# A change to a kernel

A Trainium2 kernel in raw Bass. Each change is traced through the code before it is run; then its result is given, and at the end why.

## The inputs

From the reference program:

~~~python
D_MODEL = 1024
BATCH = 1
SEQ = 512
DEPTH = 2
N_MIXERS = 4
F32 = jnp.float32
ROPE_THETA = 10000.0
DEEPNORM_ALPHA = (2.0 * DEPTH) ** 0.25
DEEPNORM_BETA = (8.0 * DEPTH) ** -0.25
LN_EPS = 1e-5
NEG_INF = -1e30
D_FF = ((8 * D_MODEL + 3 * 256 - 1) // (3 * 256)) * 256
RWKV_HEAD_DIM = 64
RWKV_HEADS = D_MODEL // RWKV_HEAD_DIM
RWKV_LORA_DECAY = 64
RWKV_LORA_ICLR = 64
RWKV_LORA_GATE = 128
RWKV_GN_EPS = 64e-5
GDN_HEAD_DIM = 128
GDN_HEADS = D_MODEL // GDN_HEAD_DIM
GDN_CONV = 4
GDN_CHUNK = 64
GDN_QKV = 3 * GDN_HEADS * GDN_HEAD_DIM
GDN_PROJ = 4 * GDN_HEADS * GDN_HEAD_DIM + 2 * GDN_HEADS
DIFF_HEADS = 8
DIFF_HEAD_DIM = D_MODEL // (2 * DIFF_HEADS)
ATTN_Q_BLOCK = 128
SWA_HEAD_DIM = 64
SWA_Q_HEADS = D_MODEL // SWA_HEAD_DIM
SWA_KV_HEADS = SWA_Q_HEADS // 8
SWA_WINDOW = 128
SWA_QKV = (SWA_Q_HEADS + 2 * SWA_KV_HEADS) * SWA_HEAD_DIM
N_MIXERS_2 = 2
SSD_D_INNER = 2 * D_MODEL
SSD_HEAD_DIM = 64
SSD_N_HEADS = SSD_D_INNER // SSD_HEAD_DIM
SSD_N_GROUPS = 4
def setup_inputs(seed=0):
    out = dict(first_inputs(seed))
    for name, value in second_inputs(seed + 1).items():
        if name != "x":
            out[name + "_2"] = value
    return out
def setup_inputs(seed=0):
    import zlib
    import numpy as np
    out = dict(_drawn_inputs(seed))
    spreads = {}
    factors = {'rwkv_w1': 5.496,
     'rwkv_w2': 5.271,
     'rwkv_a0': 3.896,
     'rwkv_gn_g': 6.497,
     'rwkv_gn_b': 7.539,
     'gdn_norm_g': 6.526,
     'ssd_conv_b_2': 3.652,
     'ssd_d_2': 8.0,
     'ssd_norm_w_2': 4.989,
     'moe_b_router_group_2': 8.0,
     'moe_b_router_expert_2': 8.0}
    for name, (base, spread) in spreads.items():
        noise = np.random.default_rng([zlib.crc32(name.encode()), seed]).standard_normal(out[name].shape)
        drawn = base * np.exp(spread * noise) if base else spread * noise
        out[name] = jnp.asarray(drawn.astype(out[name].dtype))
    for name, factor in factors.items():
        out[name] = (out[name] * factor).astype(out[name].dtype)
    return out
~~~

## The kernel

This version passes the check below. Parts that the changes do not touch are left out, as marked.

~~~python
import concourse.bass as bass
import numpy as np
from concourse import mybir
from concourse.alu_op_type import AluOpType as ALU
from contextlib import ExitStack
F32 = mybir.dt.float32
I32 = mybir.dt.int32
U32 = mybir.dt.uint32
ACT = mybir.ActivationFunctionType
AX = mybir.AxisListType
P = 128
T = 512
# ... lines 13 to 15 left out
BANK = 512
LAYERS = 2
# ... lines 18 to 32 left out
    def sb(self, name, shape, dt=F32):
        return self.stack.enter_context(self.nc.sbuf_tensor(f"{self.name}_{name}", shape, dt))
    def ps(self, name, shape, dt=F32):
        return self.stack.enter_context(self.nc.psum_tensor(f"{self.name}_{name}", shape, dt))
    def sem(self, name):
        s = self.stack.enter_context(self.nc.semaphore(f"{self.name}_{name}"))
        self.sems.append(s)
        return s
# ... lines 41 to 57 left out
        self.tile, self.sem, self.pieces, self.total = tile, sem, pieces, 0
# ... lines 59 to 67 left out
    def __init__(self, k, st, ring, shape, space=None):
# ... lines 69 to 72 left out
        self.first = k.ahead.view([P] + shape)
# ... lines 74 to 96 left out
    def __init__(self, eng, sem, start=0):
        self.eng, self.sem, self.n = eng, sem, start
# ... lines 99 to 102 left out
def accumulate(nc, out, pairs):
    for i, (lhsT, rhs) in enumerate(pairs):
        last = nc.tensor.matmul(out, lhsT, rhs, start=(i == 0), stop=(i == len(pairs) - 1))
    return last
def keep_busy(nc, k, out, n):
    for _ in range(n):
        nc.tensor.matmul(out, k.ident[:, :], k.causal[:, 1, :], start=True, stop=True)
# ... lines 110 to 115 left out
    def __init__(self, nc, k, st, ada_w, ada_b, ga_dram, chunks, sums, per=4):
        self.nc, self.k, self.ga_dram, self.chunks, self.sums = nc, k, ga_dram, chunks, sums
        self.half = self.CW // 2
        self.w = [ada_w[l].rearrange("(k p) n -> p k n", p=P) for l in range(LAYERS)]
        self.b = ada_b
        self.per, self.parts = per, DK // per
        self.ring = st.sb("ada_ring", [P, 2, per, self.CW])
        self.acc, self.bias, self.row = st.sb("ada_acc", [P, self.CW]), st.sb("ada_bias", [P, self.CW]), st.sb("ada_row", [1, self.CW])
# ... lines 124 to 128 left out
        self.rows = 0
# ... lines 130 to 202 left out
    ps = st.ps("ada_sums", [P, BANK])
# ... lines 204 to 206 left out
    parts = (slice(0, HALF), slice(HALF, DK))
    scale, shift = turn
    with Stage(nc, "const") as st:
        rows = [st.sb(f"rows{i}", [P, P]) for i in range(len(tables))]
        sig = st.sb("sig", [P, DK])
        w, acc = st.sb("ada_w", [P, N, DK, CW]), st.sb("ada_acc", [P, N, CW])
        turned, xt, sums = st.ps("turned", [P, len(tables), BANK]), st.ps("xt", [P, 2, BANK]), st.ps("sums", [P, 2, BANK])
        loaded = [st.sem(f"loaded{i}") for i in range(len(tables))]
        w_in = [[st.sem(f"w_in{n}_{half}") for half in range(2)] for n in range(N)]
        ready, turned_done = st.sem("pool_step"), st.sem("turned_done")
# ... lines 217 to 376 left out
        self.nc, self.k, self.ga, self.g, self.b, self.turn, self.out, self.at = nc, k, ga, g, b, turn, out, at
# ... lines 378 to 380 left out
        self.var_done, self.root_done, self.inv_done, self.scaled_done = (st.sem("var_done"), st.sem("root_done"), st.sem("inv_done"),
                                                                          st.sem("scaled_done"))
        self.first_done, self.second_done, self.turned = st.sem("first_half_done"), st.sem("second_half_done"), st.sem("turned")
        self.taken_a, self.taken_d, self.cols_done = st.sem("taken_by_act"), st.sem("taken_by_dve"), st.sem("cols_done")
        self.stored, self.pool_step = st.sem("stored"), st.sem("pool_step")
# ... lines 386 to 390 left out
        scale, shift = self.turn
# ... lines 392 to 399 left out
    def vector_tile(self, step, tt, ys, ready=None, ps=None):
# ... lines 401 to 444 left out
        step = Chain(pool, self.pool_step)
# ... lines 446 to 480 left out
def project_norm_stage(nc, k, name, h, n_k, w, ga_row, ln_g, ln_b, turn, out, at, ahead=True, follow=False):
    RING, PER = 4, 2
# ... lines 483 to 561 left out
    def __init__(self, nc, k, st, name, width, fold=None):
        self.nc, self.k, self.width = nc, k, width
        self.fold = fold if fold is not None else (lambda ap: ap)
        self.ps = st.ps("seven", [P, self.BANKS, BANK])
# ... lines 566 to 568 left out
        self.c11_done, self.c12_done, self.c21_done, self.c22_done = (st.sem(f"{n}_done") for n in ("c11", "c12", "c21", "c22"))
# ... lines 570 to 610 left out
    def first(self, act, n):
        act.wait_ge(self.made, 7 * n + 1)
        if n >= 2:
            act.wait_ge(self.u2_done, n - 1)
        act.activation(self.p1[:, n % 2, :], self.bank(n, self.P1), ACT.Copy).then_inc(self.p1_done, 1)
# ... lines 616 to 680 left out
        for half in range(2):
# ... lines 682 to 720 left out
            both, act_out = st.sb("both", [P, 2, 2, T]), st.sb("act_out", [P, 2, T])
# ... lines 722 to 795 left out
    W = 4 * P
# ... lines 797 to 881 left out
def rwkv_stages(nc, k, p, x, ga_row, ln_g, ln_b, gn_g_row, gn_b_row, turn, out, ada_args):
    with Stage(nc, "rwkv") as outer:
# ... lines 884 to 904 left out
            ps = st.ps("ps", [P, BANKS, BANK])
# ... lines 906 to 1082 left out
        with Stage(nc, "rwkv_rec") as st:
            ITEMS, GR, LEVELS, HB = NC * 4, 4, 7, P // 2
            W = 4 * HB
            N, PHASES = ITEMS // 2, 7
# ... lines 1087 to 1102 left out
            A, B, C_, D_ = range(4)
# ... lines 1104 to 1126 left out
            def item(i, q):
                return 2 * (i - 1) + q // PHASES, q % PHASES
            def parts(n):
                g = n % GR
                return [(side, pair, 2 * g + pair, slice(64 * side, 64 * side + 64)) for pair in range(2) for side in range(2)]
# ... lines 1132 to 1350 left out
                    def take_turned(c):
                        act.wait_ge(s["turn_made"], c + 1)
                        for half in range(2):
                            last = act.activation(bh[:, half * 4:half * 4 + 4, chunk(c)],
                                                  ps[:, A + half, :].rearrange("p (d t) -> p d t", d=4), ACT.Copy)
                        last.then_inc(s["turn_taken"], 1)
# ... lines 1357 to 1488 left out
                                dve.sem_inc(s["s_taken"], 1)
# ... lines 1490 to 1551 left out
def transpose_stage(nc, k, name, jobs):
    with Stage(nc, name) as st:
        ps = st.ps("ps", [P, 4, BANK])
        made, taken_a, taken_d = st.sem("made"), st.sem("taken_by_act"), st.sem("taken_by_dve")
        with nc.Block() as block:
            @block.tensor
            def _(pe):
                for n, (srcs, _) in enumerate(jobs):
                    if n >= 4:
                        pe.wait_ge((taken_a, taken_d)[n % 2], (n - 4) // 2 + 1)
                    for q in range(4):
                        last = nc.tensor.transpose(ps[:, n % 4, q * P:(q + 1) * P], srcs[q], k.ident[:, :])
                    last.then_inc(made, 1)
            @block.scalar
            def _(act):
                for n in range(0, len(jobs), 2):
                    act.wait_ge(made, n + 1)
                    act.activation(jobs[n][1], ps[:, n % 4, :].rearrange("p (a t) -> p a t", a=4), ACT.Copy).then_inc(taken_a, 1)
            @block.vector
            def _(dve):
                for n in range(1, len(jobs), 2):
                    dve.wait_ge(made, n + 1)
                    nc.vector.tensor_copy(jobs[n][1], ps[:, n % 4, :].rearrange("p (a t) -> p a t", a=4)).then_inc(taken_d, 1)
def gdn_stages(nc, k, a, ga_row, ln_g, ln_b, turn, out):
    H, HW = GDN_HEADS, P
    w_in = a["gdn_w_in"][0]
    with Stage(nc, "gdn") as outer:
# ... lines 1579 to 1583 left out
        with Stage(nc, "gdn_proj") as st:
            CW, RING, BANKS = 256, 2, 5
# ... lines 1586 to 1595 left out
            ps, norm = st.ps("ps", [P, BANKS, BANK]), st.ps("norm", [P, 2, BANK])
# ... lines 1597 to 1663 left out
                            nc.tensor.matmul(norm[:, n % 2, :], k.ones[:, :], sq[:, n % 2, :], start=True, stop=True).then_inc(s["norm_done"], 1)
# ... lines 1665 to 1762 left out
        with Stage(nc, "gdn_rec") as st:
            ITEMS, LEVELS, HB, PHASES = NC * 2, 7, P // 2, 7
            N, W = ITEMS // 2, 4 * HB
            A, B, C_, D_ = range(4)
            at = st.sb("at", [P, ITEMS, 4, P])
# ... lines 1768 to 1788 left out
            def item(i, q):
                return 2 * (i - 1) + q // PHASES, q % PHASES
            with nc.Block() as block:
# ... lines 1792 to 1796 left out
                def _(pool):
# ... lines 1798 to 1800 left out
                    for i in range(N):
                        for lv in range(LEVELS - 1):
                            for h in range(2):
# ... lines 1804 to 1814 left out
                                if lv == 1:
                                    part = at[:, 2 * i + h, :, :]
                                    nc.gpsimd.tensor_tensor(part, part, k.causal[:, 1:2, :].to_broadcast([P, 4, P]), ALU.mult).then_inc(s["at_masked"], 1)
                @block.tensor
                def _(pe):
                    spare = px[:, 0, W:W + P]
# ... lines 1821 to 1941 left out
                def _(act):
# ... lines 1943 to 1945 left out
                    def take_turned(c):
                        act.wait_ge(s["turn_made"], c + 1)
                        for half in range(2):
                            last = act.activation(yt[:, half * 4:half * 4 + 4, chunk(c)], ps[:, A + half, :, :], ACT.Copy)
                        last.then_inc(s["turn_taken"], 1)
# ... lines 1951 to 2117 left out
SSD_HEADS, SSD_GROUPS, SSD_INNER = 32, 4, 2048
SSD_EPS = 1e-5
B_NORM_W = CONV * QKV_TILES
def ssd_stages(nc, k, a, ln_g, ln_b, turn, out):
    H, G, E, N, HP = SSD_HEADS, SSD_GROUPS, SSD_HEADS // SSD_GROUPS, P, 64
# ... lines 2123 to 2125 left out
    taps, bias = k.colc, k.colc[:, CONV * SSD_TILES:5 * SSD_TILES]
    with Stage(nc, "ssd") as outer:
        z = outer.sb("z", [P, TT, SSD_INNER])
        with Stage(nc, "ssd_mix") as mix:
            feat, xdt, bt = mix.sb("feat", [P, N_FEAT, T]), mix.sb("xdt", [P, TT, SSD_INNER]), mix.sb("bt", [P, TT, G * N])
            dt, da, cs, e_cs, e_rest, e_last = (mix.sb(n, [P, TT, H]) for n in ("dt", "da", "cs", "e_cs", "e_rest", "e_last"))
            with Stage(nc, "ssd_proj") as st:
                CW, RING, BANKS = 256, 2, 5
                first = SSD_INNER
# ... lines 2135 to 2144 left out
                ps, turned = st.ps("ps", [P, BANKS, BANK]), st.ps("turned", [P, 2, BANK])
# ... lines 2146 to 2149 left out
                rows = lambda r: r[:, :].rearrange("p (a h) -> p a h", a=1).to_broadcast([P, TT, H])
                with nc.Block() as block:
# ... lines 2152 to 2249 left out
                    def _(dve):
# ... lines 2251 to 2254 left out
                        for half in range(2):
                            part = slice(half * 64, (half + 1) * 64)
                            nc.vector.tensor_copy(d_col[part, 0:X_TILES], by_head[part, :, half]).then_inc(s["d_done"], 1)
# ... lines 2258 to 2263 left out
                        nc.vector.scalar_tensor_tensor(da[:, :, :], dt[:, :, :], -1.0, rows(alog_row), ALU.mult, ALU.mult).then_inc(s["da_done"], 1)
# ... lines 2265 to 2278 left out
                        for g_ in range(N_FEAT):
                            convolution(g_)
                            if g_ == 1:
# ... lines 2282 to 2284 left out
                                nc.vector.tensor_tensor(e_rest[:, :, :], e_last[:, :, :], cs[:, :, :], ALU.subtract).then_inc(s["arg_done"], 1)
# ... lines 2286 to 2292 left out
            with Stage(nc, "ssd_scan") as st:
                ITEMS, LAG = NC * G, 5
# ... lines 2295 to 2304 left out
                item = lambda n: (n // G, n % G, n % 2)
                with nc.Block() as block:
# ... lines 2307 to 2319 left out
                    def _(pe):
# ... lines 2321 to 2347 left out
                        for n in range(ITEMS):
# ... lines 2349 to 2352 left out
                            for q in range(4):
                                nc.tensor.matmul(y[:, b, q * P:(q + 1) * P], feat[:, g * 4 + q, t], k.ident[:, :], start=(q == 0), stop=False,
                                                 skip_group_check=True)
# ... lines 2356 to 2382 left out
                    def _(act):
                        def decays(n):
# ... lines 2385 to 2394 left out
                            act.activation(dec[:, b, :, :], dec[:, b, :, :], ACT.Exp, scale=-1.0).then_inc(s["exp_done"], 1)
                        def turned(n):
                            c, g, _ = item(n)
                            act.wait_ge(s["tp_made"], n + 1)
                            for q in range(4):
                                last = act.activation(z[:, c, g * GW + q * P:g * GW + (q + 1) * P], tp[:, q, :], ACT.Copy,
                                                      scale=k.colb[:, B_NORM_W + g * 4 + q:B_NORM_W + g * 4 + q + 1])
# ... lines 2402 to 2417 left out
                    def _(dve):
                        step = Chain(dve, s["dve_step"])
                        def mask(c):
# ... lines 2421 to 2448 left out
                        for n in range(ITEMS):
# ... lines 2450 to 2463 left out
                            dve.wait_ge(s["exp_done"], n + 1)
# ... lines 2465 to 2479 left out
ATT_HEADS, ATT_GROUPS, ATT_HD = 8, 3, 64
ROPE_HALF = 8
ROPE_THETA = 500000.0
STRIDE = 4
NEG = -1e30
def attention_stages(nc, k, a, ln_g, ln_b, turn, out):
    R, G, H = STRIDE, ATT_GROUPS, ATT_HEADS
    HB = H * ATT_HD
    w_qkv = a["attn_w_qkv_2"][0]
    with Stage(nc, "att") as outer:
        kqt = outer.sb("kqt", [P, G, 2, 4, R, P])
        v = outer.sb("v", [P, R, G, HB])
        ot = outer.sb("ot", [P, 4, T])
        with Stage(nc, "att_tok") as tk:
            qk = tk.sb("qk", [P, R, G, 2, HB])
            cos, sin = tk.sb("cos", [P, R, ROPE_HALF]), tk.sb("sin", [P, R, ROPE_HALF])
            with Stage(nc, "att_proj") as st:
                RING, CB, CW = 2, 3 * G, SevenTokens.CW
                PIECES = CB * HB // CW
                space = kqt[:, :, :, :, :, :].rearrange("p g w q r n -> p (g w q r n)")
                ring = Pieces(k, st, RING, [DK, CW], space)
                at = RING * DK * CW
                to = at + 2 * 4 * DK // 2 * P
                seven = SevenTokens(nc, k, st, space[:, at:to].rearrange("p (m s k n) -> p m s k n", m=2, s=4, k=DK // 2),
                                    space[:, to:to + DK * T].rearrange("p (k r n) -> p k r n", k=DK, r=R))
                t1, t2 = st.sb("t1", [P, 2, R, H, ROPE_HALF]), st.sb("t2", [P, 2, R, H, ROPE_HALF])
# ... lines 2506 to 2511 stand in the diff
                C3 = float(np.float32(TWO_PI - C1 - C2))
                ROUND = 12582912.0
                LIM = 3.1415925
                def quarter(n):
                    b, c0 = n // 2, n % 2 * CW
                    tile = v[:, :, b // 3, :] if b % 3 == 2 else qk[:, :, b // 3, b % 3, :]
                    return lambda i, j: tile[:, i:R:2, c0 + j * P:c0 + (j + 1) * P]
                with nc.Block() as block:
                    @block.sync
                    def _(sp):
                        sp.dma_start(pos_i[:, :], a["positions_2"][0].rearrange("(j r) -> j r", r=R)).then_inc(pos_in, 16)
                        for n in range(PIECES):
# ... lines 2524 to 2531 stand in the diff
                            ring.wait(pool, n)
                            seven.sums(pool, n, ring[n])
                        pool.wait_ge(seven.sums_done, 4 * PIECES)
                    @block.tensor
                    def _(pe):
                        for n in range(PIECES):
                            ring.wait(pe, n)
                            if n == 0:
                                pe.wait_ge(seven.x_done, 2)
                            seven.products(pe, n, seven.operands(n, ring[n]))
                    @block.scalar
                    def _(act):
                        seven.by_stride(act)
                        for n in range(PIECES):
                            seven.first(act, n)
                            seven.corner(act, n, quarter(n))
# ... lines 2548 to 2552 left out
                    def _(dve):
                        step = Chain(dve, dstep)
                        def tables():
# ... lines 2556 to 2560 left out
                            step(nc.vector.tensor_tensor(ang[:, :, :], pos[:, :].unsqueeze(2).to_broadcast([P, R, ROPE_HALF]),
                                                         freq[:, :].rearrange("p (a i) -> p a i", a=1).to_broadcast([P, R, ROPE_HALF]), ALU.mult))
# ... lines 2563 to 2572 left out
                        def rotate(b):
                            dve.wait_ge(seven.c11_done, 2 * b + 2)
                            dve.wait_ge(seven.c12_done, 2 * b + 2)
                            dve.wait_ge(tables_done, 2)
                            x = qk[:, :, b // 3, b % 3, :].rearrange("p r (h d) -> p r h d", h=H)
                            xa, xb = x[:, :, :, 0:ROPE_HALF], x[:, :, :, ROPE_HALF:2 * ROPE_HALF]
                            rows = lambda t_: t_[:, :, :].unsqueeze(2).to_broadcast([P, R, H, ROPE_HALF])
                            step(nc.vector.tensor_tensor(t1[:, 0], xa, rows(cos), ALU.mult))
                            step(nc.vector.tensor_tensor(t1[:, 1], xb, rows(sin), ALU.mult))
                            step(nc.vector.tensor_tensor(t2[:, 0], xb, rows(cos), ALU.mult))
                            step(nc.vector.tensor_tensor(t2[:, 1], xa, rows(sin), ALU.mult))
                            step(nc.vector.tensor_tensor(xa, t1[:, 0], t1[:, 1], ALU.subtract))
                            step(nc.vector.tensor_tensor(xb, t2[:, 0], t2[:, 1], ALU.add))
                        seven.once(dve)
                        for n in range(PIECES):
                            seven.combine(dve, n, quarter(n))
                            if n == 0:
# ... lines 2590 to 2732 stand in the diff
ASSIGN = 2 * T
FIRST = 32
MORE = ASSIGN // SLOTS
MAX_BLOCKS = FIRST + MORE
ROUNDS = T // SLOTS
def moe_stages(nc, k, a, l, turn, out):
    E, HID, HK = MOE_EXPERTS, MOE_HIDDEN, MOE_HIDDEN // P
    x_rows, y_rows = k.x_rows[l], k.y_rows[l]
    with Stage(nc, f"moe{l}") as outer:
        gates = outer.sb("gates", [P, TT, 2])
        xi, yi = outer.sb("xi", [P, TT, 2], U32), outer.sb("yi", [P, TT, 2], U32)
# ... lines 2744 to 2753 left out
        with Stage(nc, f"route{l}") as st:
# ... lines 2755 to 2762 left out
            big = st.sb("big", [P, TT, MOE_GROUPS, MOE_PER])
# ... lines 2764 to 2777 left out
            with nc.Block() as block:
# ... lines 2779 to 2784 left out
                def _(pe):
# ... lines 2786 to 2792 left out
                    accumulate(nc, pct[:, :], [(k.ones[:, :], m[:, q, :]) for q in range(TT)]).then_inc(s["counted"], 1)
                @block.scalar
                def _(act):
                    act.wait_ge(s["exp_asked"], 1)
                    act.activation(eg[:, :, :], eg[:, :, :], ACT.Exp).then_inc(s["exp_done"], 1)
                    act.wait_ge(s["exp_asked"], 2)
                    act.activation(ew[:, :], ew[:, :], ACT.Exp).then_inc(s["exp_done"], 1)
                @block.gpsimd
                def _(pool):
                    nc.gpsimd.iota(io[:, :], pattern=[[1, E]], base=0, channel_multiplier=0, allow_small_or_imprecise_dtypes=True).then_inc(s["iota_done"], 1)
                    nc.gpsimd.iota(iom[:, :], pattern=[[1, MOE_PER]], base=-64, channel_multiplier=0, allow_small_or_imprecise_dtypes=True).then_inc(s["iota_done"], 1)
# ... lines 2804 to 2810 left out
                def _(dve):
# ... lines 2812 to 2828 left out
                    dve.sem_inc(s["exp_asked"], 1)
# ... lines 2830 to 2837 left out
                    dve.sem_inc(s["exp_asked"], 1)
# ... lines 2839 to 2844 left out
                    dve.wait_ge(s["exp_done"], 2)
# ... lines 2846 to 2867 left out
                    dve.sem_inc(s["rows_done"], 1)
# ... lines 2869 to 2898 left out
        with Stage(nc, f"experts{l}") as st:
            HALF = D // 2
# ... lines 2901 to 2907 left out
                              st.ps("py", [P, 2, HALF]))
# ... lines 2909 to 2914 left out
            with nc.Block() as block:
                @block.sync
                def _(sp):
                    more = pairs_after_first(sp)
                    def load(i, b, first=False):
# ... lines 2920 to 2923 left out
                        for half in range(2):
                            sp.dma_start(xg[half * SLOTS:(half + 1) * SLOTS, b, :],
                                         x_rows[bass.ds(r0, SLOTS), half * HALF:(half + 1) * HALF]).then_inc(x_in[b], 16)
# ... lines 2927 to 3063 left out
def program(nc, a, out):
    ga_dram = nc.dram_tensor("ga_rows", (LAYERS, 2, D), F32).ap()
    x_rows = [nc.dram_tensor(f"x_rows{l}", (ASSIGN + 2 * SLOTS, D), F32).ap() for l in range(LAYERS)]
    y_rows = [nc.dram_tensor(f"y_rows{l}", (MAX_BLOCKS * SLOTS, D), F32).ap() for l in range(LAYERS)]
    r8 = lambda v: v.rearrange("(t p) -> t p", p=P)
    with Stage(nc, "kept") as kept, ExitStack() as stack:
        sb = lambda name, shape, dt=F32: stack.enter_context(nc.sbuf_tensor(name, shape, dt))
        k = Kept()
        k.x_rows, k.y_rows = x_rows, y_rows
        k.x = sb("x_tok", [P, TT, D])
        k.ut = sb("ut", [P, DK, T + 1])
        k.ident, k.ones, k.per_head = sb("ident", [P, P]), sb("ones", [P, P]), sb("per_head", [P, P])
# ... lines 3076 to 3082 left out
        rows = lambda w: w.rearrange("(k p) n -> p k n", p=P)[:, 0:2, :]
# ... lines 3084 to 3118 left out
        self.w, self.b, self.sem, self.a = tile[:, 0:DK, :], tile[:, DK, :], sem, a
# ... lines 3120 to 3135 left out
    for name, value in inputs.items():
# ... lines 3137 to 3145 left out
~~~

## The check

Each version is built for the chip and then run in the instruction-level simulator with its race detector on. The run must end, and the outputs must be finite and agree with the reference within bounds. A version can fail by a data race, a semaphore race, a deadlock, NaN or inf, wrong values, a read of memory that it has not written, or a refusal by the build. The simulator fills memory that was never written with NaN and refuses most reads of bytes that still belong to an earlier tile.

## Change 1, to the kernel above

~~~diff
--- before.py
+++ after.py
@@ -2506,6 +2506,8 @@
                 pos_i, pos = st.sb("pos_i", [P, R], I32), st.sb("pos", [P, R])
                 freq, ang, turns = st.sb("freq", [P, ROPE_HALF]), st.sb("ang", [P, R, ROPE_HALF]), st.sb("turns", [P, R, ROPE_HALF])
                 pos_in, dstep, ready, tables_done = st.sem("pos_in"), st.sem("dve_step"), st.sem("ready"), st.sem("tables_done")
+                v_out, v_back = st.sem("v_out"), st.sem("v_back")
+                spare = k.x_rows[LAYERS - 1][0:T, 0:HB]
                 TWO_PI = 2 * np.pi
                 C1 = float(np.float32(6.28125))
                 C2 = float(np.float32(np.round((TWO_PI - C1) * 2 ** 21) / 2 ** 21))
@@ -2524,8 +2526,16 @@
                             if ring.reused(n) is not None:
                                 sp.wait_ge(seven.made, 7 * (ring.reused(n) + 1))
                             ring.load(sp, n, w_qkv[:, n * CW:(n + 1) * CW].rearrange("(k p) n -> p k n", p=P))
+                            if n == 9:
+                                for done in (seven.c11_done, seven.c12_done, seven.c21_done, seven.c22_done):
+                                    sp.wait_ge(done, 6)
+                                sp.dma_start(spare.rearrange("(n r) c -> n r c", r=R), v[:, :, 0, :]).then_inc(v_out, 16)
+                            if n == 12:
+                                sp.wait_ge(v_out, 16)
+                                sp.dma_start(v[:, :, 0, :], spare.rearrange("(t p) c -> p t c", p=P)).then_inc(v_back, 16)
                         k.ahead.next(sp)
                         sp.wait_ge(pos_in, 16)
+                        sp.wait_ge(v_back, 16)
                     @block.gpsimd
                     def _(pool):
                         for n in range(PIECES):
@@ -2590,143 +2600,229 @@
                                 tables()
                             if n % 2 and n // 2 % 3 != 2:
                                 rotate(n // 2)
-            transpose_stage(nc, k, "att_turn", [([qk[:, r, g, w, q * P:(q + 1) * P] for q in range(4)], kqt[:, g, w, :, r, :])
+            transpose_stage(nc, k, "att_turn", [([qk[:, r, g, w, q * P:(q + 1) * P] for q in range(4)],
+                                                    kqt[:, g, w, :, :, :].rearrange("p q r n -> p q (r n)")[:, :, r:T:R] if g == 0 else
+                                                    kqt[:, g, w, :, r, :])
                                                 for g in range(G) for w in range(2) for r in range(R)])
         with Stage(nc, "att_core") as st:
-            KEYS = T + 2 * P
-            m0, m12 = st.sb("m0", [P, R, R, P]), st.sb("m12", [P, 2, P])
+            DEEP, PER, HALVES = 3, 8, 2
+            NP = H // 2
+            ITEMS = PER * NP
+            LAG = 13
+            W = 2 * P
+            SCALE = ATT_HD ** -0.5
+            mask = st.sb("mask", [P, 3, HALVES, W])
             apart = st.sb("apart", [P, P], I32)
-            DEEP = 3
-            s_ = st.sb("s", [P, DEEP, KEYS])
-            pr = st.sb("pr", [P, DEEP, KEYS])
-            pt = st.sb("pt", [P, 2, 6, P])
-            top, ntop, l, rl = (st.sb(n, [P, DEEP]) for n in ("top", "ntop", "l", "rl"))
-            psc = st.ps("psc", [P, 2, 2, BANK])
+            s_ = st.sb("s", [P, DEEP, HALVES, W])
+            pr = st.sb("pr", [P, 2, PER, HALVES, W])
+            pt = st.sb("pt", [P, 2, 4, P])
+            stat, rows = st.sb("stat", [P, 2, R, 64]), st.sb("rows", [P, T])
+            ntop, fac = st.sb("ntop", [P, DEEP, HALVES]), st.sb("fac", [P, 2, 2, R, 2])
+            big, part, whole = st.sb("big", [P, 2, R, 2]), st.sb("part", [P, 2, 2, R, 2]), st.sb("whole", [P, 2, 2, R, 2])
+            psc = st.ps("psc", [P, DEEP, HALVES, W])
             pst = st.ps("pst", [P, 2, BANK])
             pso = st.ps("pso", [P, 2, BANK])
-            names = ("pool_step", "apart_done", "bits_done", "masks_done", "s_made", "s_taken", "max_done", "exp_done", "inv_done", "norm_done",
-                     "t_made", "t_taken", "o_made", "o_taken", "dve_step")
+            pss = st.ps("pss", [P, BANK])
+            names = ("pool_step", "apart_done", "bits_done", "masks_done", "s_made", "s_taken", "max_done", "exp_done", "norm_done",
+                     "t_made", "t_taken", "o_made", "o_taken", "dve_step", "stat_clear", "stat_turned", "rows_taken", "stat_back",
+                     "part_asked", "part_done", "fac_done")
             s = {n: st.sem(n) for n in names}
-            ITEMS = R * H
-            SCALE = ATT_HD ** -0.5
+            def item(n):
+                hp, j = n // PER, n % PER
+                return hp, j // 4, j % 4 // 2 * 2, j % 2
+            def sums_of(hp, kind, i0, hh, which):
+                c = kind * 32 + hh * 2 + which
+                return stat[:, hp % 2, i0:i0 + 2, c:c + 1]
+            whole_tile = lambda w, q: kqt[:, 0, w, q, :, :].rearrange("p r n -> p (r n)")
             with nc.Block() as block:
                 @block.gpsimd
                 def _(pool):
                     step = Chain(pool, s["pool_step"])
+                    step(nc.gpsimd.memset(mask[:, :, :, :], 0.0))
                     nc.gpsimd.iota(apart[:, :], pattern=[[-1, P]], base=T, channel_multiplier=1).then_inc(s["apart_done"], 1)
-                    step(nc.gpsimd.memset(m0[:, :, :, :], 0.0))
-                    for base, sign in ((0, 1), (P, -1)):
-                        step(nc.gpsimd.affine_select(out=m0[:, :, :, :], in_=m0[:, :, :, :], compare_op=ALU.is_ge, fill=NEG, base=base,
-                                                     pattern=[[sign, R], [-sign, R], [-4 * sign, P]], channel_multiplier=4 * sign))
-                    step(nc.gpsimd.memset(m12[:, 0, :], 0.0))
+                    step(nc.gpsimd.affine_select(out=mask[:, 0, 0, :], in_=mask[:, 0, 0, :], compare_op=ALU.is_ge, fill=NEG, base=0,
+                                                 pattern=[[-1, W]], channel_multiplier=1))
+                    band = mask[:, :, :, :].rearrange("p a h n -> p (a h) n")[:, 1:4, :]
+                    for base, sign in ((P, 1), (0, -1)):
+                        step(nc.gpsimd.affine_select(out=band, in_=band, compare_op=ALU.is_ge, fill=NEG, base=base,
+                                                     pattern=[[0, 3], [-sign, W]], channel_multiplier=sign))
                     pool.wait_ge(s["bits_done"], 1)
-                    for w in range(2):
-                        step(nc.gpsimd.affine_select(out=m12[:, w, :], in_=m12[:, w, :], compare_op=ALU.is_ge, fill=NEG, base=0,
-                                                     pattern=[[-1, P]], channel_multiplier=1))
+                    past = mask[:, 2, :, :].rearrange("p h (g n) -> p (h g) n", g=2)
+                    step(nc.gpsimd.affine_select(out=past, in_=past, compare_op=ALU.is_ge, fill=NEG, base=0,
+                                                 pattern=[[0, 4], [-1, P]], channel_multiplier=1))
                     pool.sem_inc(s["masks_done"], 1)
                     for n in range(ITEMS):
-                        b = n % DEEP
-                        pool.wait_ge(s["inv_done"], n + 1)
-                        nc.gpsimd.tensor_scalar(pr[:, b, :], pr[:, b, :], rl[:, b:b + 1], None, ALU.mult).then_inc(s["norm_done"], 1)
+                        hp, kind, i0, hh = item(n)
+                        pool.wait_ge(s["fac_done"], hp + 1)
+                        for a in range(HALVES):
+                            half = pr[:, hp % 2, n % PER, a, :]
+                            last = nc.gpsimd.tensor_scalar(half, half, fac[:, hp % 2, kind, i0 + a, hh:hh + 1], None, ALU.mult)
+                        last.then_inc(s["norm_done"], 1)
                 @block.tensor
                 def _(pe):
                     def scores(n):
-                        r, h, b = n // H, n % H, n % 2
-                        f, q = slice(64 * (h % 2), 64 * (h % 2) + 64), h // 2
+                        hp, kind, i0, hh = item(n)
+                        f = slice(64 * hh, 64 * hh + 64)
+                        if n >= DEEP:
+                            pe.wait_ge(s["s_taken"], n - DEEP + 1)
+                        for a in range(HALVES):
+                            i = i0 + a
+                            if kind == 0:
+                                k0 = max(i - 1, 0) * P
+                                last = nc.tensor.matmul(psc[:, n % DEEP, a, :], whole_tile(0, hp)[f, i * P:(i + 1) * P],
+                                                        whole_tile(1, hp)[f, k0:k0 + W], start=True, stop=True)
+                            else:
+                                for g in (1, 2):
+                                    last = nc.tensor.matmul(psc[:, n % DEEP, a, (g - 1) * P:g * P], kqt[f, g, 0, hp, i, :],
+                                                            kqt[f, g, 1, hp, i, :], start=True, stop=True)
+                        last.then_inc(s["s_made"], 1)
+                    def turn_stats(hp):
+                        pe.wait_ge(s["stat_clear"], 1)
+                        pe.wait_ge(s["exp_done"], PER * (hp + 1))
+                        if hp:
+                            pe.wait_ge(s["fac_done"], hp)
+                        for i in range(R):
+                            last = nc.tensor.matmul(pss[0:36, i * P:(i + 1) * P], stat[:, hp % 2, i, 0:36], k.ident[:, :], start=True, stop=True)
+                        last.then_inc(s["stat_turned"], 1)
+                    def turn_back(hp):
+                        pe.wait_ge(s["rows_taken"], 2 * (hp + 1))
+                        for i in range(R):
+                            nc.tensor.matmul(pss[:, 16 + 4 * i:20 + 4 * i], rows[0:4, i:T:R], k.ident[0:4, 0:4], start=True, stop=True)
+                            last = nc.tensor.matmul(pss[:, 4 * i:4 * i + 4], rows[32:36, i * P:(i + 1) * P], k.ident[32:36, 32:36],
+                                                    start=True, stop=True)
+                        last.then_inc(s["stat_back"], 1)
+                    def turn_probs(n):
+                        hp = n // PER
+                        pe.wait_ge(s["norm_done"], n + 1)
                         if n >= 2:
-                            pe.wait_ge(s["s_taken"], n - 1)
-                        nc.tensor.matmul(psc[:, b, 0, :], kqt[f, 0, 0, q, r, :], kqt[f, 0, 1, q, :, :], start=True, stop=True)
-                        for g in (1, 2):
-                            last = nc.tensor.matmul(psc[:, b, 1, (g - 1) * P:g * P], kqt[f, g, 0, q, r, :], kqt[f, g, 1, q, r, :], start=True, stop=True)
-                        last.then_inc(s["s_made"], 1)
-                    def turn_probs(n):
-                        if n % 2 == 0:
-                            keep_busy(nc, k, pso[:, (max(n, 1) - 1) // 2 % 2, P:2 * P], 4 if n else 18)
-                        pe.wait_ge(s["norm_done"], n + 1)
-                        if n:
-                            pe.wait_ge(s["t_taken"], n)
-                        for m in range(6):
-                            last = nc.tensor.transpose(pst[:, m // 4, (m % 4) * P:(m % 4 + 1) * P], pr[:, n % DEEP, m * P:(m + 1) * P], k.ident[:, :])
+                            pe.wait_ge(s["t_taken"], n - 1)
+                        flat = pr[:, hp % 2, n % PER, :, :].rearrange("p h n -> p (h n)")
+                        for m in range(4):
+                            last = nc.tensor.transpose(pst[:, n % 2, m * P:(m + 1) * P], flat[:, m * P:(m + 1) * P], k.ident[:, :])
                         last.then_inc(s["t_made"], 1)
-                    for n in range(DEEP):
-                        if n == 2:
-                            keep_busy(nc, k, pso[:, 0, P:2 * P], 16)
-                        scores(n)
-                    turn_probs(0)
-                    for n in range(ITEMS):
-                        r, h, b = n // H, n % H, n % 2
-                        f = slice(64 * (h % 2), 64 * (h % 2) + 64)
-                        if n + DEEP < ITEMS:
-                            scores(n + DEEP)
-                        if n + 1 < ITEMS:
-                            turn_probs(n + 1)
+                    def outputs(n):
+                        hp, kind, i0, hh = item(n)
+                        f, h = slice(64 * hh, 64 * hh + 64), 2 * hp + hh
                         pe.wait_ge(s["t_taken"], n + 1)
-                        if n >= 4 and n % 2 == 0:
-                            pe.wait_ge(s["o_taken"], n // 2 - 1)
-                        accumulate(nc, pso[f, (n // 2) % 2, 0:P],
-                                   [(v[:, (m if m < 4 else r), max(0, m - 3), h * ATT_HD:(h + 1) * ATT_HD], pt[:, b, m, :]) for m in range(6)]
-                                   ).then_inc(s["o_made"], 1)
+                        if hp >= 2 and n % PER == 0:
+                            pe.wait_ge(s["o_taken"], hp - 1)
+                        for a in range(HALVES):
+                            i = i0 + a
+                            for c in range(1 if kind == 0 and i == 0 else 2):
+                                if kind == 0:
+                                    value, at = v[:, max(i - 1, 0) + c, 0, h * ATT_HD:(h + 1) * ATT_HD], slice(i * P, (i + 1) * P)
+                                else:
+                                    value, at = v[:, i, 1 + c, h * ATT_HD:(h + 1) * ATT_HD], slice(i, T, R)
+                                last = nc.tensor.matmul(pso[f, hp % 2, at], value, pt[:, n % 2, 2 * a + c, :],
+                                                        start=(kind == 0 and i == 0), stop=(kind == 1 and i == R - 1 and c == 1),
+                                                        skip_group_check=True)
+                        last.then_inc(s["o_made"], 1)
+                    for i in range(ITEMS + LAG + 1):
+                        if i < ITEMS:
+                            scores(i)
+                            if i < LAG:
+                                keep_busy(nc, k, pso[:, 1, 0:P], 2 if i >= DEEP else 8)
+                        if i >= PER + 2 and (i - 2) % PER == 0 and i <= ITEMS + 2:
+                            turn_stats((i - 2) // PER - 1)
+                        if i >= PER + 3 and (i - 3) % PER == 0 and i <= ITEMS + 3:
+                            turn_back((i - 3) // PER - 1)
+                        if LAG <= i < ITEMS + LAG:
+                            turn_probs(i - LAG)
+                        if i >= LAG + 1:
+                            outputs(i - LAG - 1)
                 @block.scalar
                 def _(act):
                     def exponents(n):
-                        b = n % DEEP
+                        hp, kind, i0, hh = item(n)
                         act.wait_ge(s["max_done"], n + 1)
-                        if n >= DEEP:
-                            act.wait_ge(s["t_made"], n - DEEP + 1)
-                        act.activation(pr[:, b, :], s_[:, b, :], ACT.Exp, bias=ntop[:, b:b + 1], scale=SCALE, accum_out=l[:, b:b + 1]).then_inc(s["exp_done"], 1)
+                        if n >= 2 * PER:
+                            act.wait_ge(s["t_made"], n - 2 * PER + 1)
+                        l = sums_of(hp, kind, i0, hh, 1)
+                        for a in range(HALVES):
+                            last = act.activation(pr[:, hp % 2, n % PER, a, :], s_[:, n % DEEP, a, :], ACT.Exp, bias=ntop[:, n % DEEP, a:a + 1],
+                                                  scale=SCALE, accum_out=l[:, a, :])
+                        last.then_inc(s["exp_done"], 1)
+                    def parts(hp):
+                        act.wait_ge(s["part_asked"], hp + 1)
+                        act.activation(part[:, :, :, :, :], part[:, :, :, :, :], ACT.Exp, scale=SCALE).then_inc(s["part_done"], 1)
                     def take_turned(n):
-                        b = n % 2
                         act.wait_ge(s["t_made"], n + 1)
                         if n >= 2:
                             act.wait_ge(s["o_made"], n - 1)
-                        act.activation(pt[:, b, 0:4, :], pst[:, 0, :].rearrange("p (a t) -> p a t", a=4), ACT.Copy)
-                        act.activation(pt[:, b, 4:6, :], pst[:, 1, 0:2 * P].rearrange("p (a t) -> p a t", a=2), ACT.Copy).then_inc(s["t_taken"], 1)
-                    for n in range(DEEP - 1):
-                        exponents(n)
-                    for n in range(ITEMS):
-                        if n + DEEP - 1 < ITEMS:
-                            exponents(n + DEEP - 1)
-                        take_turned(n)
+                        act.activation(pt[:, n % 2, :, :], pst[:, n % 2, :].rearrange("p (a t) -> p a t", a=4), ACT.Copy).then_inc(s["t_taken"], 1)
+                    act.wait_ge(s["stat_clear"], 1)
+                    for i in range(ITEMS + LAG):
+                        if i < ITEMS:
+                            exponents(i)
+                        if i >= PER + 2 and (i - 2) % PER == 0 and i <= ITEMS + 2:
+                            parts((i - 2) // PER - 1)
+                        if i >= LAG:
+                            take_turned(i - LAG)
                 @block.vector
                 def _(dve):
                     step = Chain(dve, s["dve_step"])
+                    nc.vector.memset(stat[:, :, :, :], 0.0).then_inc(s["stat_clear"], 1)
+                    dve.wait_ge(s["stat_clear"], 1)
                     dve.wait_ge(s["apart_done"], 1)
                     step(nc.vector.tensor_scalar(apart[:, :], apart[:, :], 3, None, ALU.bitwise_and))
-                    step(nc.vector.tensor_scalar(m12[:, 1, :], apart[:, :], 0.0, None, ALU.is_equal))
-                    step(nc.vector.tensor_scalar(m12[:, 1, :], m12[:, 1, :], -1.0, -NEG, ALU.add, ALU.mult))
+                    dve.wait_ge(s["pool_step"], 1)
+                    for a in range(HALVES):
+                        step(nc.vector.tensor_scalar(mask[:, 2, a, P:W], apart[:, :], 0.0, None, ALU.is_equal))
+                    bits = mask[:, 2, :, P:W]
+                    step(nc.vector.tensor_scalar(bits, bits, -1.0, -NEG, ALU.add, ALU.mult))
                     dve.sem_inc(s["bits_done"], 1)
                     dve.wait_ge(s["masks_done"], 1)
                     def first(n):
-                        r, b, d = n // H, n % 2, n % DEEP
+                        hp, kind, i0, hh = item(n)
+                        d = n % DEEP
                         dve.wait_ge(s["s_made"], n + 1)
                         if n >= DEEP:
                             dve.wait_ge(s["exp_done"], n - DEEP + 1)
-                        step(nc.vector.tensor_tensor(s_[:, d, 0:T], psc[:, b, 0, :], m0[:, r, :, :].rearrange("p a b -> p (a b)"), ALU.add))
-                        nc.vector.tensor_tensor(s_[:, d, T:KEYS], psc[:, b, 1, 0:2 * P], m12[:, :, :].rearrange("p a b -> p (a b)"), ALU.add).then_inc(s["s_taken"], 1)
+                        nc.vector.tensor_tensor(s_[:, d, :, :], psc[:, d, :, :], mask[:, 2 if kind else i0 // 2, :, :], ALU.add).then_inc(s["s_taken"], 1)
                         dve.wait_ge(s["s_taken"], n + 1)
-                        step(nc.vector.tensor_reduce(top[:, d:d + 1], s_[:, d, :], AX.X, ALU.max))
-                        nc.vector.tensor_scalar(ntop[:, d:d + 1], top[:, d:d + 1], -SCALE, None, ALU.mult).then_inc(s["max_done"], 1)
-                    def inverse_sum(n):
-                        d = n % DEEP
-                        dve.wait_ge(s["exp_done"], n + 1)
-                        if n >= DEEP:
-                            dve.wait_ge(s["norm_done"], n - DEEP + 1)
-                        nc.vector.reciprocal(rl[:, d:d + 1], l[:, d:d + 1]).then_inc(s["inv_done"], 1)
-                    def take_pair(n):
-                        r, h = n // H, n % H
-                        dve.wait_ge(s["o_made"], n + 1)
-                        nc.vector.tensor_copy(ot[:, h // 2, r:T:R], pso[:, (n // 2) % 2, 0:P]).then_inc(s["o_taken"], 1)
-                    for n in range(DEEP):
-                        first(n)
-                    inverse_sum(0)
-                    for n in range(ITEMS):
-                        if n + 1 < ITEMS:
-                            inverse_sum(n + 1)
-                        if n + DEEP < ITEMS:
-                            first(n + DEEP)
-                        if n >= 2 and n % 2 == 0:
-                            take_pair(n - 1)
-                    take_pair(ITEMS - 1)
+                        top = sums_of(hp, kind, i0, hh, 0).rearrange("p i x -> p (i x)")
+                        step(nc.vector.tensor_reduce(top, s_[:, d, :, :], AX.X, ALU.max))
+                        nc.vector.tensor_scalar(ntop[:, d, :], top, -SCALE, None, ALU.mult).then_inc(s["max_done"], 1)
+                    def take_rows(hp):
+                        dve.wait_ge(s["stat_turned"], hp + 1)
+                        nc.vector.tensor_copy(rows[0:4, :], pss[0:4, :]).then_inc(s["rows_taken"], 1)
+                        nc.vector.tensor_copy(rows[32:36, :].rearrange("p (n r) -> p r n", r=R),
+                                              pss[32:36, :].rearrange("p (r n) -> p r n", r=R)).then_inc(s["rows_taken"], 1)
+                    def both(hp, which):
+                        own = stat[:, hp % 2, :, :].rearrange("p i (g x) -> p g i x", g=2)[:, :, :, which:4:2]
+                        other = pss[:, 0:32].rearrange("p (g i x) -> p g i x", g=2, i=R)[:, :, :, which:4:2]
+                        return own, other
+                    def ask_parts(hp):
+                        dve.wait_ge(s["stat_back"], hp + 1)
+                        own, other = both(hp, 0)
+                        step(nc.vector.tensor_tensor(big[:, :, :, :], own, other, ALU.max))
+                        step(nc.vector.tensor_tensor(part[:, 0], own, big[:, :, :, :], ALU.subtract))
+                        step(nc.vector.tensor_tensor(part[:, 1], other, big[:, :, :, :], ALU.subtract))
+                        dve.sem_inc(s["part_asked"], 1)
+                    def factors(hp):
+                        dve.wait_ge(s["part_done"], hp + 1)
+                        own, other = both(hp, 1)
+                        step(nc.vector.tensor_tensor(whole[:, 0], own, part[:, 0], ALU.mult))
+                        step(nc.vector.tensor_tensor(whole[:, 1], other, part[:, 1], ALU.mult))
+                        step(nc.vector.tensor_tensor(big[:, :, :, :], whole[:, 0], whole[:, 1], ALU.add))
+                        step(nc.vector.reciprocal(big[:, :, :, :], big[:, :, :, :]))
+                        if hp >= 2:
+                            dve.wait_ge(s["norm_done"], PER * (hp - 1))
+                        nc.vector.tensor_tensor(fac[:, hp % 2], part[:, 0], big[:, :, :, :], ALU.mult).then_inc(s["fac_done"], 1)
+                    def take_outputs(hp):
+                        dve.wait_ge(s["o_made"], PER * (hp + 1))
+                        nc.vector.tensor_copy(ot[:, hp, :], pso[:, hp % 2, :]).then_inc(s["o_taken"], 1)
+                    for i in range(ITEMS + LAG + 2):
+                        if i < ITEMS:
+                            first(i)
+                        if i >= PER + 1 and (i - 1) % PER == 0 and i <= ITEMS + 1:
+                            take_rows((i - 1) // PER - 1)
+                        if i >= PER + 2 and (i - 2) % PER == 0 and i <= ITEMS + 2:
+                            ask_parts((i - 2) // PER - 1)
+                        if i >= PER + 3 and (i - 3) % PER == 0 and i <= ITEMS + 3:
+                            factors((i - 3) // PER - 1)
+                        if i >= PER + LAG + 1 and (i - LAG - 1) % PER == 0:
+                            take_outputs((i - LAG - 1) // PER - 1)
         project_norm_stage(nc, k, "att_norm", ot, 4, a["attn_w_o_2"][0], None, ln_g, ln_b, turn, out, LAYERS * 2 + 2)
 MOE_GROUPS, MOE_PER, MOE_EXPERTS, MOE_HIDDEN = 4, 8, 32, 512
 SLOTS = 64
~~~

### Trace

1. Hunks in order.
 - Names: semaphores `v_out`, `v_back`; `spare`, rows 0..511 and columns 0..511 of `k.x_rows[1]`.
 - SP queue: at n = 9 a DMA of `v[:, :, 0, :]` to `spare`, at n = 12 one back, with a final wait on `v_back`.
 - `att_turn`: for g = 0 the destination becomes token ordered through `[:, :, r:T:R]`.
 - `att_core`: rewritten. New `mask`, `stat`, `rows`, `fac`, `part`, `whole`, `big`; PSUM `psc`, `pst`, `pso`, `pss`; 32 items, LAG 13; a split softmax whose two parts are joined per head pair.

2. Is `v[:, :, 0, :]` complete at the copy out? CB = 9 blocks of 512 columns in pieces of 256 give 18 pieces. Block b = 2 (g = 0, value) is pieces 4 and 5, hence four waits at 6. `rotate` uses `2 * b + 2` on c11 and c12, one count per piece; the increments of c21 and c22 are left out. The preceding ring loads need only pieces up to 7, so the wait closes no cycle. Row 4n+r receives `v[n, r]`; the return puts row t·128+p into `v[p, t]`, after `sp.wait_ge(v_out, 16)`. The Trainium skill says the full increment means the data landed, so the DRAM read is ordered. Other engines are by then writing g = 1 or 2, disjoint bytes, and SP waits on `v_back` before the block ends.

3. `att_turn`: source (r, n) goes to n·4+r inside a q row of 512. `whole_tile(w, q)` reads the same 512 as tokens, so layout and reader agree.

4. Space. PSUM: `psc` 3·2·256·4 = 6144 B, three banks; `pst` two, `pso` two, `pss` one: eight, the old count. SBUF: the stage takes about 54 KiB against about 34 before, but `att_tok` held 48 KiB of `qk` in the same place plus the projection buffers, so growth fits the visible peak unless left-out buffers differ.

5. Masks. mask[0,0] keeps p ≥ n for block 0. The band view covers mask[0,1], mask[1,0], mask[1,1], with keys from (i−1)·128: P+p−n ≥ 0 and n−p ≥ 0, a distance of 0..128, as old m0. mask[2] is causal twice, its second half also needing (p−n)&3 = 0. DVE writes mask[2] after `pool_step` ≥ 1, the memset. Pool meanwhile edits only mask[0] and mask[1], then waits on `bits_done`; DVE waits on `masks_done`. The bytes are ordered.

6. Scores and slots. scores(3) waits `s_taken` 1, first(0)'s read of bank 0. first(3) waits `exp_done` 1 before rewriting `s_` and `ntop` slot 0. exponents(16) waits `t_made` 1 before `pr[0][0]`. scores(31) waits 29. Adjacent items use opposite 64-row halves but different `psc` banks.

7. Is `stat` overwritten early? Pair 2 writes `stat[0]` from first(16). DVE passed take_rows(0) at i = 9 (`stat_turned` 1) and factors(0) at i = 11, so both PE and DVE reads of pair 0 are over. ACT's sums at item 16 follow `max_done` 17. Columns 4..31 come from the memset, which ACT and PE wait for through `stat_clear`.

8. Joining. c = kind·32+hh·2+which. The turn gives rows 0..3 for kind 0 in token order; the copy of rows 32..35 permutes (r n) to (n r), also token order. turn_back puts kind 1's values at tokens i·128+p into columns 4i, and kind 0's at tokens 4p+i into 16+4i, which matches g of `both`. Each DVE instruction has one PSUM input. Every query sees itself in both parts, so tops are finite, and exp(SCALE·(own−big))/sum is the right factor. For the next pair `pss` is rewritten only after `fac_done`, past the last read; `rows` only after `stat_back`.

9. turn_back alternates lhsT partitions 0..3 and 32..35 into one bank with four columns each. Could these collide? The Trainium skill (PSUM) says two TensorE writes from different row tiles in one bank and quadrant can collide at four or more columns. It also says matmuls start and finish in program order, while small row tiles overlap. No semaphore separates them. Whether the simulator's race detector applies this to one queue is not shown. A possible fault stays open.

10. Outputs. For each half f the first matmul is kind 0, i = 0 with start, clearing the bank's bits over those two quadrants; later columns overwrite and then add. kind 1 writes `slice(i, T, R)` after all 512 columns are set. The two hh halves are different quadrants. keep_busy touches `pso` bank 1 up to i = 12; outputs(8) is at i = 22 and starts afresh. outputs(16) at i = 30 waits `o_taken` 1, made by DVE at i = 22. Values use `v[:, i-1+c, 0]` in token order and `v[:, i, 1+c]` strided, matching the keys.

11. Deadlock by hand. DVE i = 9 waits for turn_stats(0) at PE i = 10; scores(10) needs `s_taken` 8, already given, and `exp_done` 8 follows max 8. DVE i = 10 waits on turn_back(0) at PE i = 11; scores(11) needs 9, given. DVE i = 11 waits on parts(0), after exponents(10), whose max is done. turn_probs(0) at i = 13 needs Pool after factors(0). Middle: DVE i = 18 waits PE i = 19; PE i = 18 does outputs(4), needing `t_taken` 5 from ACT i = 17, and exponents(17) has max 18. factors(2) at i = 27 waits `norm_done` 8, free since `fac_done` 1. Last: turn_stats(3) i = 34, factors(3) i = 35, outputs(31) i = 45, take_outputs(3) i = 46 of range 47. All counts are reached.

12. Pool's two multiplies per item increment only on the second. Each core finishes its share of the first before the second, and completion needs all cores, so `norm_done` covers both. `pt` and `pst` are held by `o_made` n−1 and `t_taken` n−1.

13. Weighing: dataflow, masks, accumulation and waits close. Two doubts remain: row tiles sharing `pss` in turn_back, and the merge `p i x -> p (i x)` of a strided view with a dimension of size one, whose treatment by the builder is not shown. The riskiest new access is the in-place return into `v[:, :, 0, :]`, closed by `sp.wait_ge(v_out, 16)`. The forecast is a pass, with a PSUM conflict in `pss` as the likeliest failure.

Verdict before the run: it passes the check (chance of passing: 72 in 100).

### Result

The version failed with a data race.

~~~text
PsumBankConflict: PSUM bank conflict (core 0): PE WRITE(att_core_pss) and the earlier PE WRITE(att_core_pss) both use PSUM bank 7, partitions 0-31, and nothing orders them: the earlier instruction is PE instruction #11237 and engine PE is only synchronized with PE instructions through #11232. PSUM collision: two Tensor Engine matmuls from different row tiles (stationary operands at SBUF partitions 0 and 32, tiling mode 32x128) write the same PSUM bank quadrant (partitions 0-127 and 0-127) without ordering. The PE array runs different row tiles of one tiling mode concurrently; on trn2 this is NRT error 1004 (PSUM_COLLISION) at 4 or more fp32 columns per matmul and silently wrong sums at 1-2 columns.
Prior Instruction I-22810 :  PE Matmult wait:S[att_core_rows_taken]>=2 out=[dt.float32@att_core_pss_set+16:[[512, 128], [1, 4]]] in=[dt.float32@ident_set:[[128, 4], [1, 4]], dt.float32@att_core_rows_set:[[512, 4], [4, 128]]] start_tensor_calc=True stop_tensor_calc=True tile_size=(32, 128) tile_position=(0, 0) 
Current Instruction I-22811 :  PE Matmult out=[dt.float32@att_core_pss_set:[[512, 128], [1, 4]]] in=[dt.float32@ident_set+4128:[[128, 4], [1, 4]], dt.float32@att_core_rows_set+16384:[[512, 4], [1, 128]]] start_tensor_calc=True stop_tensor_calc=True tile_size=(32, 128) tile_position=(32, 0) 
~~~

## Trying a fix

Step 9 found this. I-22810 writes `att_core_pss` columns 16 to 19 from row tile (0, 0) and I-22811 columns 0 to 3 from (32, 0), four columns each, in bank 7. The groups need a completed PE wait between them; `stat_back` can supply it without another bank.

~~~diff
--- before.py
+++ after.py
@@ -2688,5 +2688,8 @@
                         pe.wait_ge(s["rows_taken"], 2 * (hp + 1))
                         for i in range(R):
-                            nc.tensor.matmul(pss[:, 16 + 4 * i:20 + 4 * i], rows[0:4, i:T:R], k.ident[0:4, 0:4], start=True, stop=True)
+                            last = nc.tensor.matmul(pss[:, 16 + 4 * i:20 + 4 * i], rows[0:4, i:T:R], k.ident[0:4, 0:4], start=True, stop=True)
+                        last.then_inc(s["stat_back"], 1)
+                        pe.wait_ge(s["stat_back"], 2 * hp + 1)
+                        for i in range(R):
                             last = nc.tensor.matmul(pss[:, 4 * i:4 * i + 4], rows[32:36, i * P:(i + 1) * P], k.ident[32:36, 32:36],
                                                     start=True, stop=True)
@@ -2794,5 +2797,5 @@
                         return own, other
                     def ask_parts(hp):
-                        dve.wait_ge(s["stat_back"], hp + 1)
+                        dve.wait_ge(s["stat_back"], 2 * (hp + 1))
                         own, other = both(hp, 0)
                         step(nc.vector.tensor_tensor(big[:, :, :, :], own, other, ALU.max))
~~~

All four row-tile-0 matmuls now finish before the first from partition 32, and `rows_taken` or `fac_done` separates the pairs. `stat_back` reaches 2 * hp + 1, then 2 * hp + 2, which DVE awaits; the next pair increments only after `fac_done`. PE waits only on its already issued work, so no cycle forms. `psc` reuse already waits for `s_taken`. Space is unchanged. The remaining risk is a fault later in the joining, outputs or numerical values that the first message hid. Chance of passing: 84 in 100.

The patched version passed the check.

The pass confirms that the wait between the two row-tile groups closes the reported conflict and that the doubled DVE count is reached; the patched version was not run on a chip. The patch cures the fault, because PE truly waits for the first group to finish. It gives up the overlap between the two groups in `turn_back` and keeps the rest of the change.

## Why change 1 failed

The Trainium skill's PSUM page decides the case: two TensorE writes from different row tiles of one tiling mode may not be in flight together in one bank and quadrant. The rule goes by bank and quadrant, so disjoint columns do not help. Before the change, `pss` and `turn_back` did not exist; `scores` kept opposite row halves in different `psc` banks. A chip would be harmed too: that page gives error 1004 at four or more fp32 columns per matmul.

The trace in hindsight. Step 9 found the exact pair and the rule, then left it open: "Whether the simulator's race detector applies this to one queue is not shown." It set program order of matmuls against a rule whose own subject is two TensorE writes. The slices, the column counts, the shared bank and the missing wait already met every condition on the PSUM page, so step 13 should have ranked it a fault, not a doubt.

Step 13's other doubt, the `p i x -> p (i x)` merge, is unfounded: the patched version keeps that line and passes.

Step 6 reached the right contrast: opposite row halves in `scores` use different `psc` banks, and a return to the same bank waits on `s_taken`. The matmuls of `turn_back` that step 9 examines had neither protection.

Step 4's sum is slightly off: the buffers come to 54,232 bytes, about 53 KiB, not 54; nothing turns on it.

To carry over. When a change adds matmuls of one tiling mode whose operands start at different 32-partition row groups, check whether they write the same PSUM bank and quadrant with no wait or explicit drain between them; disjoint columns and one TensorE queue do not make that safe.
